# Two-layer transformer trunk: differential attention, retention, and routed mixture-of-experts

A Trainium2 kernel in raw Bass, and a series of changes to it. Each change is traced through the code, then its result is given.

SyncE streams weight tiles in the sequence given by `order` into twelve ring slots, counting arrivals in `landed` and awaiting `tiles_used` before it reloads a slot. TensorE forms the modulation rows, the projections, the attention or retention products and the expert products in eight PSUM banks, while ScalarE and VectorE evict the banks, apply norms and activations, and split operands into high and low parts. The Pool queue stores modulation rows to `mod_dram` and spreads them back over the partitions. Each layer ends with a loop over expert pairs, in which `npass` gives the number of passes for each pair. Named semaphores with running counts are the only order between engines.

## The inputs

The reference program's inputs, by name, type and shape:

~~~text
x: float32 [1, 256, 1024]
c: float32 [1, 1024]
norm_mix: float32 [2, 1024]
norm_ffn: float32 [2, 1024]
ada_w: float32 [2, 1024, 6144]
ada_b: float32 [2, 6144]
da_w_in: float32 [1, 1024, 3072]
da_w_out: float32 [1, 1024, 1024]
da_lq1: float32 [1, 64]
da_lk1: float32 [1, 64]
da_lq2: float32 [1, 64]
da_lk2: float32 [1, 64]
da_subln: float32 [1, 128]
ret_w_in: float32 [1, 1024, 6144]
ret_w_out: float32 [1, 2048, 1024]
ret_gn: float32 [1, 2048]
router_w: float32 [2, 1024, 64]
router_b: float32 [2, 64]
exp_w1: float32 [2, 64, 1024, 256]
exp_w3: float32 [2, 64, 1024, 256]
exp_w2: float32 [2, 64, 256, 1024]
sh_w1: float32 [2, 1024, 256]
sh_w3: float32 [2, 1024, 256]
sh_w2: float32 [2, 256, 1024]
final_norm: float32 [1024]
~~~

## The kernel

This version passes the check below. Parts that the changes do not touch are left out, as marked.

~~~python
import math
from contextlib import ExitStack
import concourse.bass as bass
from concourse import mybir
F32 = mybir.dt.float32
BF16 = mybir.dt.bfloat16
F32R = mybir.dt.float32r
I32 = mybir.dt.int32
ALU = mybir.AluOpType
ACT = mybir.ActivationFunctionType
AX_X = mybir.AxisListType.X
P = 128
EPS = 1e-6
RING = 12
TW = 2048
SLOTS = 64
DA_HEADS, DA_DH = 8, 64
RET_HEADS, RET_DK = 4, 256
GROUPS, TOPG, TOPK = 8, 4, 8
ROUTED_SCALE = 2.5
FAR = 1e30
LATER = [(1, s) for s in range(4)] + [(0, s) for s in range(2, 6)] + [(1, 4), (1, 5)]
AT_PROJ = [2, 5, 8, 11]
AT_ITEM = [1, 3, 6, 9, 11, 14]
def plan_stream():
    later = [[("ada", l, 4 * s + q) for q in range(4)] for l, s in LATER]
    order = [("ada", 0, i) for i in range(8)]
    for i in range(12):
        order.append(("mix_in", 0, i))
        if i in AT_PROJ:
            order += later[AT_PROJ.index(i)]
    order += sum(later[4:], [])
    order += [("mix_out", 0, i) for i in range(4)]
    order += [("shared", 0, i) for i in range(3)] + [("pad",)] * 2
    moe = {0: len(order)}
    order += [("expert", 0, i) for i in range(192)]
    order += [("mix_in", 1, i) for i in range(24)] + [("mix_out", 1, i) for i in range(8)]
    order += [("shared", 1, i) for i in range(3)] + [("pad",)]
    moe[1] = len(order)
    order += [("expert", 1, i) for i in range(192)]
    return order, moe
def trunk(nc, x, c, norm_mix, norm_ffn, ada_w, ada_b, da_w_in, da_w_out, da_lq1, da_lk1, da_lq2, da_lk2,
          da_subln, ret_w_in, ret_w_out, ret_gn, router_w, router_b, exp_w1, exp_w3, exp_w2,
          sh_w1, sh_w3, sh_w2, final_norm, out):
    _, T, D = x.shape
    TC, KD = T // P, D // P
    E = router_w.shape[2]
    PAIRS = E // 2
    NH = D // 512
    LAM_INIT = 0.8 - 0.6 * math.exp(-0.3 * 0)
    DEPTH = 2
    DA_ITEMS = 2 * DA_HEADS
    order, MOE0 = plan_stream()
    where = {key: n for n, key in enumerate(order) if key[0] != "pad"}
    loads = [sum(1 for m in range(n % RING, n + 1, RING) if order[m][0] != "pad") for n in range(len(order))]
    assert all(MOE0[l] % 3 == 0 for l in range(DEPTH))
    with ExitStack() as ctx:
        def sb(name, shape, dt=F32):
            return ctx.enter_context(nc.sbuf_tensor(name, shape, dt))
        def sb2(name, width):
            with nc.sbuf_tensor(name + "_r", [P, width], F32R) as as_f32r:
                pass
            return sb(name, [P, width]), as_f32r
        def sem(name):
            return ctx.enter_context(nc.semaphore(name))
        ring, ring_r = zip(*(sb2(f"ring{i}", 3 * TW) for i in range(RING // 3)))
        X = sb("X", [P, TC, D])
        HH, HH_r = sb2("HH", 2 * TC * D)
        h = HH[:, 0:TC * D].rearrange("p (c d) -> p c d", c=TC)
        hT_hi = HH_r[:, TC * D:].rearrange("p (k t) -> p k t", k=KD)
        mods, mods_r = sb2("mods", 6 * D)
        gains = mods[:, :].rearrange("p (s d) -> p s d", s=6)
# ... lines 73 to 100 left out
        banks = [ctx.enter_context(nc.psum_tensor(f"bank{i}", [P, 512], F32)) for i in range(8)]
        mod_dram = nc.dram_tensor("mod_dram", [DEPTH, 6, D], F32, kind="Internal").ap()
# ... lines 103 to 128 left out
                ("mix_out", 0): (arena_r[:, 4096:6144], arena_r[:, 10240:12288]),
                ("mix_out", 1): (mods_r[:, 3 * D:5 * D], arena_r[:, 8192:10240]),
                ("shared", 0): (arena_r[:, 10240:12288], arena_r[:, 3072:5120]),
                ("shared", 1): (arena_r[:, 10240:12288], arena_r[:, 3072:5120])}
        rw_hi = arena_r[:, 8192:9216].rearrange("p (k m) -> p k m", k=KD)
        rw_lo = arena_r[:, 9216:10240].rearrange("p (k m) -> p k m", k=KD)
        da_sq = arena[:, 2048:4096].rearrange("p (c h d) -> p c h d", c=TC, h=DA_HEADS)
        ret_junk = cb.rearrange("p k m -> p (k m)").bitcast(BF16)
        parts = arena[:, 0:3072].bitcast(BF16).rearrange("p (c r d) -> p c r d", c=TC, r=3)
        xg = arena[:, 8736:9760].rearrange("p (k n) -> p k n", k=KD)
        y = arena_r[:, 3072:5120].rearrange("p (r d) -> p r d", r=2)
        S = arena_r[:, 5120:5376]
        Pg = arena[:, 5376:5504].bitcast(BF16).rearrange("p (c n) -> p c n", c=TC)
# ... lines 142 to 201 left out
        U = [{n: sem(f"{n}{l}") for n in (
# ... lines 203 to 208 left out
        written = sem("written")
        def tile_src(key):
            kind, l, i = key
            if kind == "ada":
                s, q = i // 4, i % 4
                return ada_w[l].rearrange("(p k) n -> p k n", k=KD)[:, :, s * D + q * 256:s * D + q * 256 + 256]
            if kind == "mix_in":
                w = (da_w_in if l == 0 else ret_w_in)[0]
                return w.rearrange("(p k) n -> p k n", k=KD)[:, :, i * 256:(i + 1) * 256]
            if kind == "mix_out":
                w = (da_w_out if l == 0 else ret_w_out)[0]
                return w[i * 256:(i + 1) * 256, :].rearrange("(b p) n -> p b n", p=P)
            w = (sh_w1, sh_w3, sh_w2)[i][l]
            return w.rearrange("(p k) n -> p k n", k=KD) if i < 2 else w.rearrange("(p b) n -> p b n", b=2)
        def slot(n):
            return ring[n % RING // 3][:, (n % 3) * TW:(n % 3 + 1) * TW]
        def slot_r(n):
            return ring_r[n % RING // 3][:, (n % 3) * TW:(n % 3 + 1) * TW]
        def tile_in(n):
            return slot(n).rearrange("p (k n) -> p k n", k=KD)
        def tile_out(n):
            return slot(n).rearrange("p (b n) -> p b n", b=2)
        def arrived(eng, n):
            eng.wait_ge(landed[n % RING], 16 * loads[n])
        split = [("mix_in", 0, i) for i in range(12)] + [("mix_out", 0, i) for i in range(4)] + [("shared", 0, i) for i in range(2)]
        split += [("mix_in", 1, i) for i in range(24)] + [("mix_out", 1, i) for i in range(8)] + [("shared", 1, i) for i in range(2)]
        by_pool = [("shared", l, 1) for l in range(DEPTH)]
        by_dve = [key for key in split if key not in by_pool]
        def parts_of(key):
            kind, l, i = key
            hi, lo = high[kind, l][i % 2], slot_r(where[key])
            if kind == "mix_out":
                return [a.rearrange("p (b n) -> p b n", b=2) for a in (hi, lo)]
            return [a.rearrange("p (k n) -> p k n", k=KD) for a in (hi, lo)]
        block = ctx.enter_context(nc.Block())
        @block.sync
        def _(sp):
            def one(n):
                if n >= RING:
                    sp.wait_ge(tiles_used, n - RING + 1)
                sp.dma_start(tile_in(n) if order[n][0] != "mix_out" and order[n][0:3:2] != ("shared", 2) else tile_out(n),
                             tile_src(order[n])).then_inc(landed[n % RING], 16)
            at = 0
            for l in range(DEPTH):
                for n in range(at, MOE0[l]):
                    if order[n][0] != "pad":
                        one(n)
                with sp.Fori(0, PAIRS // 2) as it:
                    for t in range(RING):
                        n = MOE0[l] + t
                        e = it * 4 + t // 3
                        sp.wait_ge(tiles_used, it * RING + (n - RING + 1))
                        w = (exp_w1, exp_w3, exp_w2)[t % 3][l][bass.ds(e, 1), :, :]
                        if t % 3 < 2:
                            sp.dma_start(tile_in(n), w.rearrange("o (p k) n -> p (o k) n", k=KD)).then_inc(landed[n % RING], 16)
                        else:
                            sp.dma_start(tile_out(n), w.rearrange("o (p b) n -> p (o b) n", b=2)).then_inc(landed[n % RING], 16)
                at = MOE0[l] + 3 * E
        @block.gpsimd
        def _(pool):
            steps = [0]
            def step(ins):
                ins.then_inc(pool_step, 1)
                steps[0] += 1
                pool.wait_ge(pool_step, steps[0])
# ... lines 274 to 299 left out
            nc.gpsimd.memset(ret_s[:, :], 0.0).then_inc(pool_consts, 1)
            def store_rows(l, first, at, count):
                pool.wait_ge(rows_ready, at + count)
                for q in range(4):
                    pool.dma_start(mod_dram[l, first:first + count].rearrange("s (q n) -> q s n", q=4)[q:q + 1],
                                   mrow[32 * q:32 * q + 1, at:at + count, :]).then_inc(rows_stored, 16)
            def spread(l, first, count, done):
                for s in range(first, first + count):
                    pool.dma_start(gains[:, s, :], mod_dram[l, s:s + 1, :].broadcast_to([P, D])).then_inc(done, 16)
            def turn_mods(l, first):
                pool.dma_start(mod_T[:, l, first:first + 2, :],
                               mod_dram[l, first:first + 2].rearrange("s (p k) -> p s k", k=KD)
                               ).then_inc(mod_T_in[2 * l + first // 3], 16)
            for hd in range(RET_HEADS):
                nc.gpsimd.iota(decay[:, hd, :], pattern=[[1, T]], base=0, channel_multiplier=-1,
                               allow_small_or_imprecise_dtypes=True).then_inc(decay_arg, 1)
            pool.wait_ge(decay_exp, RET_HEADS)
            for hd in range(RET_HEADS):
                ins = nc.gpsimd.affine_select(out=decay[:, hd, :], in_=decay[:, hd, :], compare_op=ALU.is_ge, fill=0.0,
                                              base=0, pattern=[[1, T]], channel_multiplier=-1)
            ins.then_inc(decay_ready, 1)
            pool.wait_ge(proj_done, 12)
            nc.gpsimd.memset(HH[:, 2560:3840], 0.0).then_inc(rows_zero, 1)
            store_rows(1, 0, 0, 4)
            store_rows(0, 2, 4, 4)
# ... lines 325 to 333 left out
            for l in range(DEPTH):
# ... lines 335 to 340 left out
                pool.wait_ge(w_hi, split.index(key) + 1)
                nc.gpsimd.tensor_tensor(slot_r(where[key]), slot(where[key]), high["shared", l][1], ALU.subtract).then_inc(w_lo_pool, 1)
                pool.wait_ge(part_hi, l + 1)
                nc.gpsimd.tensor_tensor(h, h, parts[:, :, 0, :], ALU.subtract).then_inc(rest_ready, 1)
# ... lines 345 to 349 left out
                if l == 1:
                    pool.wait_ge(x_new, 6)
                    pool.dma_start(gains[:, 2, :], final_norm.rearrange("(a d) -> a d", a=1).broadcast_to([P, D])
                                   ).then_inc(last_gain, 16)
                pool.wait_ge(route_ready, l + 1)
                unit = pool.alloc_register(f"pool_unit{l}")
                pool.reg_mov(unit, 0)
# ... lines 357 to 376 left out
        def _(act):
# ... lines 378 to 384 left out
            def release(k):
                act.sem_inc(tiles_used, k)
            norms = [0]
            def norm_stats():
# ... lines 389 to 396 left out
                act.wait_ge(meansq, n + 1)
                nc.scalar.activation(rs[:, 0:TC], ss[:, 0:TC], ACT.Sqrt).then_inc(root, 1)
                norms[0] += 1
            def evict_hT():
                n = norms[0] - 1
                act.wait_ge(mod_T_in[n], 1 if n == 0 else 16)
                for m in (0, 2):
                    act.wait_ge(h_turned, 4 * n + m + 1)
                    for kk in range(2):
                        k = 2 * m + kk
                        ins = nc.scalar.activation(hT_full[:, k, :], banks[m][:, T * kk:T * kk + T], ACT.Identity,
                                                   scale=mod_T[:, n // 2, 3 * (n % 2) + 1, k:k + 1],
                                                   bias=mod_T[:, n // 2, 3 * (n % 2), k:k + 1])
                    ins.then_inc(hT_act, 1)
                for m in range(4):
                    if m % 2 == 0:
                        act.wait_ge(hT_act, 2 * n + m // 2 + 1)
                    else:
                        act.wait_ge(hT_dve, 2 * n + m // 2 + 1)
                    nc.scalar.copy(hT_hi[:, 2 * m:2 * m + 2, :], hT_full[:, 2 * m:2 * m + 2, :]).then_inc(hT_rounded, 1)
            def round_w(*key):
                if key in split:
                    arrived(act, where[key])
                    nc.scalar.copy(high[key[0:2]][key[2] % 2], slot(where[key])).then_inc(w_hi, 1)
# ... lines 421 to 427 left out
            for s in range(2):
                act.wait_ge(ada_done, s + 1)
                release(4)
            proj = [0]
            def evict_proj(dst, func=None):
                act.wait_ge(proj_done, proj[0] + 1)
                src = banks[3 + proj[0] % 4][:, :].rearrange("p (m t) -> p m t", m=2)
                if func is None:
                    nc.scalar.copy(dst, src).then_inc(proj_out, 1)
                else:
                    nc.scalar.activation(dst, src, func).then_inc(proj_out, 1)
                proj[0] += 1
                release(1)
            def mixer_out(l, tiles):
                for i in range(tiles):
                    act.wait_ge(out_done, (0 if l == 0 else 4) + i + 1)
                    release(1)
                    round_w("mix_out", l, i + 2)
            def moe(l):
# ... lines 447 to 460 left out
                release(MOE0[l] - where["shared", l, 2])
                act.wait_ge(route_ready, l + 1)
                u = U[l]
                unit = act.alloc_register(f"act_unit{l}")
                act.reg_mov(unit, 0)
                with act.Fori(0, PAIRS) as q:
                    n = act.value_load(npass[0:1, bass.ds(q, 1)], min_val=1, max_val=4)
                    with act.Fori(0, n) as i:
                        g = act.snap(unit, min_val=0, max_val=127)
                        act.wait_ge(u["gathered"], g * 2 + 1)
                        nc.scalar.copy(xg[:, 0:4, :], banks[2][:, :].rearrange("p (k n) -> p k n", k=4)).then_inc(u["xg_lo"], 1)
                        act.wait_ge(u["up_done"], g + 1)
                        nc.scalar.activation(sg[:, 0:256], banks[1][:, 0:256], ACT.Silu).then_inc(u["silu_done"], 1)
                        act.wait_ge(u["eh_turned"], g + 1)
# ... lines 475 to 478 left out
                        act.reg_add(unit, unit, 1)
            def evict_aT(n):
                act.wait_ge(a_turned, n + 1)
                W = P * (1 + n % 2)
                nc.scalar.copy(da_aT[:, n % 2, 0:1 + n % 2, :], banks[5 + n % 2][:, 0:W].rearrange("p (b q) -> p b q", q=P)
                               ).then_inc(aT_ready, 1)
            evict_hT()
            round_w("mix_in", 0, 0)
            act.dma_start(gn[:, :], ret_gn.rearrange("a (c p) -> p (a c)", p=P), allow_slow_non_contiguous=True
                          ).then_inc(late_consts_in, 16)
            for l in range(DEPTH):
                act.dma_start(rw[:, :, E * l:E * (l + 1)], router_w[l].rearrange("(p k) e -> p k e", k=KD)).then_inc(late_consts_in, 16)
                act.dma_start(rb[:, l, :], router_b[l:l + 1, :].broadcast_to([P, E])).then_inc(late_consts_in, 16)
# ... lines 492 to 498 left out
            for i in range(12):
# ... lines 500 to 506 left out
                if i in AT_PROJ:
                    act.wait_ge(ada_done, 2 + AT_PROJ.index(i) + 1)
                    release(4)
            act.wait_ge(rows_zero, 3)
# ... lines 511 to 514 left out
            for n in range(2 * DA_HEADS):
                W = P * (1 + n % 2)
                if n >= 2 and n - 2 in AT_ITEM:
                    act.wait_ge(ada_done, 6 + AT_ITEM.index(n - 2) + 1)
                    release(4)
                act.wait_ge(s_ready, n + 1)
                for m in range(2):
                    nc.scalar.activation(da_s[:, n % 2, m, 0:W], da_s[:, n % 2, m, 0:W], ACT.Exp, scale=0.125,
                                         bias=soft[:, 0, n, m:m + 1], accum_out=soft[:, 1, n, m:m + 1]).then_inc(exp_done, 1)
                if n >= 1:
                    evict_aT(n - 1)
            evict_aT(2 * DA_HEADS - 1)
            for k, at in enumerate(AT_ITEM):
                if at >= DA_ITEMS - 2:
                    act.wait_ge(ada_done, 6 + k + 1)
                    release(4)
            act.wait_ge(pv_done, DA_ITEMS)
            round_w("mix_out", 0, 0)
            act.wait_ge(o_meansq, 1)
            nc.scalar.activation(rs[:, :], ss[:, :], ACT.Sqrt).then_inc(o_root, 1)
            round_w("mix_out", 0, 1)
            for m in range(4):
                act.wait_ge(o_turned, m + 1)
                nc.scalar.activation(oT_full_at[0][:, 512 * m:512 * m + 512], banks[m][:, :], ACT.Copy, scale=subs[:, 0:1]
                                     ).then_inc(oT_full, 1)
            for m in range(4):
                act.wait_ge(oT_full, m + 1)
                nc.scalar.copy(da_oT[:, 512 * m:512 * m + 512], oT_full_at[0][:, 512 * m:512 * m + 512]).then_inc(oT_hi, 1)
# ... lines 543 to 556 left out
                    evict_proj(ret_sg[:, 2 * (i - 16):2 * (i - 16) + 2, :], ACT.Silu)
                round_w("mix_in", 1, i + 2)
            for n in range(2 * RET_HEADS):
                hd, qb = n // 2, n % 2
                act.wait_ge(pv_done, DA_ITEMS + n + 1)
                if n >= 1:
                    act.wait_ge(o_sumsq, n)
                nc.scalar.activation(ret_junk, banks[5 + n % 2][:, :], ACT.Square, accum_out=ss[:, n:n + 1]
                                     ).then_inc(o_sumsq, 1)
                nc.scalar.copy(ret_o[:, qb, hd, :], banks[5 + n % 2][:, :]).then_inc(o_ready, 1)
            act.wait_ge(o_meansq, 2)
            nc.scalar.activation(rs[:, 0:8], ss[:, 0:8], ACT.Sqrt).then_inc(o_root, 1)
            round_w("mix_out", 1, 0)
            for g in range(4):
# ... lines 571 to 582 left out
        def _(pe):
            def ada(l, s, bank):
                tiles = [where["ada", l, 4 * s + q] for q in range(4)]
                for n in tiles:
                    arrived(pe, n)
                for k in range(KD):
                    for q in range(4):
                        ins = nc.tensor.matmul(bank[32 * q:32 * q + 32, :],
                                               cb[:, k, :], tile_in(tiles[q])[:, k, :], start=(k == 0), stop=(k == KD - 1))
                ins.then_inc(ada_done, 1)
            norms = [0]
            def turn_h():
                pe.wait_ge(h_ready, TC * (norms[0] + 1))
                for m in range(4):
                    for kk in range(2):
                        for tc in range(TC):
                            ins = nc.tensor.transpose(
                                banks[m][:, T * kk + P * tc:T * kk + P * tc + P],
                                h[:, tc, :].rearrange("t (p k) -> t k p", k=KD)[:, 2 * m + kk, :], ident[:, :])
                    ins.then_inc(h_turned, 1)
                norms[0] += 1
            def hT_there():
                pe.wait_ge(hT_split, 4 * norms[0])
            def product(out, a, b, first, last):
                for i, (x1, x2) in enumerate(((0, 0), (0, 1), (1, 0))):
                    ins = nc.tensor.matmul(out, a[x1], b[x2], start=(first and i == 0), stop=(last and i == 2),
                                           skip_group_check=True)
                return ins
            def w_there(*key):
                if key in by_dve:
                    pe.wait_ge(w_lo, by_dve.index(key) + 1)
                else:
                    pe.wait_ge(w_lo_pool, by_pool.index(key) + 1)
            hTs = (hT_hi, hT_lo)
            proj = [0]
            def project(l, i, token_major):
# ... lines 619 to 630 left out
                proj[0] += 1
            def mix_out(l, tiles, src):
                for i in range(tiles):
                    w_there("mix_out", l, i)
                    ws = parts_of(("mix_out", l, i))
                    pe.wait_ge(oT_split, (i + 1 if l == 0 else 4 + i // 2 + 1))
                    for b in range(2):
                        for tc in range(TC):
# ... lines 639 to 644 left out
            def moe(l):
# ... lines 646 to 684 left out
                def combine(tc, last=False):
                    for hf in range(NH):
                        for r in range(2):
                            ins = nc.tensor.matmul(banks[4 + NH * tc + hf][:, :], S[:, P * tc:P * tc + P],
                                                   y[:, r, 512 * hf:512 * hf + 512], start=False, stop=(last and r == 1),
                                                   skip_group_check=True)
                    return ins
                pe.wait_ge(parts_ready, l + 1)
                pe.wait_ge(route_ready, l + 1)
                unit = pe.alloc_register(f"pe_unit{l}")
                pe.reg_mov(unit, 0)
                with pe.Fori(0, PAIRS // 2) as it:
                    for pair in range(2):
                        t0 = MOE0[l] + 6 * pair
                        s0 = [(t0 + 3 * j) % RING for j in range(2)]
                        w13 = [ring[s0[j] // 3][:, 0:2 * TW].rearrange("p (w k n) -> p k w n", w=2, k=KD) for j in range(2)]
                        w2 = [tile_out(t0 + 3 * j + 2) for j in range(2)]
                        def arrived_now(t):
                            pe.wait_ge(landed[(t0 + t) % RING], it * 16 + 16 * loads[t0 + t])
                        n = pe.value_load(npass[0:1, bass.ds(it * 2 + pair, 1)], min_val=1, max_val=4)
                        with pe.Fori(0, n):
                            g = pe.snap(unit, min_val=0, max_val=127)
                            pe.wait_ge(u["onehot_ready"], g + 1)
# ... lines 708 to 728 left out
                            pe.wait_ge(u["bank1_read"], g + 1)
                            for k in range(KD):
                                if k % 4 == 0:
                                    pe.wait_ge(u["xg_lo" if k == 0 else "xg_hi"], g + 1)
                                for j in range(2):
                                    if k == 0:
                                        arrived_now(3 * j)
                                        arrived_now(3 * j + 1)
                                    ins = nc.tensor.matmul(banks[1][SLOTS * j:SLOTS * (j + 1), :],
                                                           xg[:, k, SLOTS * j:SLOTS * (j + 1)], w13[j][:, k, :, :],
                                                           start=(k == 0), stop=(k == KD - 1))
                            ins.then_inc(u["up_done"], 1)
                            combine(0)
                            pe.wait_ge(u["eh_ready"], g + 1)
# ... lines 743 to 745 left out
                            combine(1).then_inc(u["combined"], 1)
                            pe.wait_ge(u["ehT_ready"], g + 1)
                            for hf in range(NH):
                                for b in range(2):
                                    for j in range(2):
                                        if hf == 0 and b == 0:
                                            arrived_now(3 * j + 2)
                                        ins = nc.tensor.matmul(banks[hf][SLOTS * j:SLOTS * (j + 1), :],
                                                               ehT[:, b, SLOTS * j:SLOTS * (j + 1)],
                                                               w2[j][:, b, 512 * hf:512 * hf + 512], start=(b == 0), stop=(b == 1))
                                ins.then_inc(u["down0" if hf == 0 else "down1"], 1)
                            pe.reg_add(unit, unit, 1)
                total = pe.snap(unit, min_val=PAIRS, max_val=128)
# ... lines 759 to 775 left out
            def later(k):
                if k >= 2:
                    pe.wait_ge(bank_rows_read, k - 1)
                ada(*LATER[k], banks[7 * (1 - k % 2)][:, 0:256])
# ... lines 780 to 785 left out
            def scores(n):
                hd, qb = n // 2, n % 2
                if n >= 2:
                    pe.wait_ge(s_ready, n - 1)
                for m in range(2):
                    ins = nc.tensor.matmul(banks[1 + 2 * (n % 2) + m][:, 0:P * (1 + qb)],
                                           qT[64 * m:64 * m + 64, hd, P * qb:P * qb + P],
                                           kT[64 * m:64 * m + 64, hd, 0:P * (1 + qb)], start=True, stop=True)
                ins.then_inc(scored, 1)
            def turn_a(n):
                pe.wait_ge(a_ready, n + 1)
                if n >= 2:
                    pe.wait_ge(o_ready, n - 1)
                for kb in range(1 + n % 2):
                    ins = nc.tensor.transpose(banks[5 + n % 2][:, P * kb:P * kb + P], da_a[:, n % 2, P * kb:P * kb + P], ident[:, :])
                ins.then_inc(a_turned, 1)
            def attend(n):
                hd, qb = n // 2, n % 2
                pe.wait_ge(aT_ready, n + 1)
                for kb in range(1 + qb):
                    ins = nc.tensor.matmul(banks[5 + n % 2][:, T:T + P], da_aT[:, n % 2, kb, :], da_v[:, kb, P * hd:P * hd + P],
                                           start=(kb == 0), stop=(kb == qb))
                ins.then_inc(pv_done, 1)
# ... lines 809 to 820 left out
            pe.wait_ge(o_normed, 1)
            pe.wait_ge(bank_rows_read, len(LATER))
            for m in range(4):
                for hh in range(2):
# ... lines 825 to 834 left out
            def ret_scores(hd):
                if hd >= 2:
                    pe.wait_ge(s_ready, DA_ITEMS + hd - 1)
                bank = banks[hd % 2]
                for kk in range(2):
                    nc.tensor.matmul(bank[:, 0:T], kT[:, 2 * hd + kk, 0:P], qT[:, 2 * hd + kk, :], start=(kk == 0), stop=(kk == 1))
                for kk in range(2):
                    ins = nc.tensor.matmul(bank[:, T:T + P], kT[:, 2 * hd + kk, P:T], qT[:, 2 * hd + kk, P:T],
                                           start=(kk == 0), stop=(kk == 1))
                ins.then_inc(scored, 1)
            def ret_attend(hd):
                pe.wait_ge(s_ready, DA_ITEMS + hd + 1)
                v = [ret_v[:, jb, 512 * hd:512 * hd + 512] for jb in range(2)]
                if hd >= 1:
                    pe.wait_ge(o_ready, DA_ITEMS + 2 * hd - 1)
                nc.tensor.matmul(banks[5][:, :], ret_s[:, 0:P], v[0], start=True, stop=True).then_inc(pv_done, 1)
                if hd >= 1:
                    pe.wait_ge(o_ready, DA_ITEMS + 2 * hd)
                nc.tensor.matmul(banks[6][:, :], ret_s[:, P:T], v[0], start=True, stop=False)
                nc.tensor.matmul(banks[6][:, :], ret_s[:, T:T + P], v[1], start=False, stop=True).then_inc(pv_done, 1)
# ... lines 855 to 871 left out
        def _(dve):
            steps = [0]
            def step(ins):
                ins.then_inc(dve_step, 1)
                steps[0] += 1
                dve.wait_ge(dve_step, steps[0])
# ... lines 878 to 884 left out
            def norm_root(last=False):
                n = norms[0]
                dve.wait_ge(sumsq, TC * (n + 1))
                nc.vector.tensor_scalar(ss[:, 0:TC], ss[:, 0:TC], 1.0 / D, EPS, ALU.mult, ALU.add).then_inc(meansq, 1)
                dve.wait_ge(root, n + 1)
                step(nc.vector.reciprocal(rs[:, 0:TC], rs[:, 0:TC]))
                if not last:
                    for tc in range(TC):
                        nc.vector.tensor_scalar(h[:, tc, :], X[:, tc, :], rs[:, tc:tc + 1], None, ALU.mult).then_inc(h_ready, 1)
                norms[0] += 1
            def evict_hT():
                n = norms[0] - 1
                dve.wait_ge(mod_T_in[n], 1 if n == 0 else 16)
                for m in (1, 3):
                    dve.wait_ge(h_turned, 4 * n + m + 1)
                    for kk in range(2):
                        k = 2 * m + kk
                        ins = nc.vector.tensor_scalar(hT_full[:, k, :], banks[m][:, T * kk:T * kk + T],
                                                      mod_T[:, n // 2, 3 * (n % 2) + 1, k:k + 1],
                                                      mod_T[:, n // 2, 3 * (n % 2), k:k + 1], ALU.mult, ALU.add)
                    ins.then_inc(hT_dve, 1)
                for m in range(4):
                    dve.wait_ge(hT_rounded, 4 * n + m + 1)
                    nc.vector.tensor_tensor(hT_lo[:, 2 * m:2 * m + 2, :], hT_full[:, 2 * m:2 * m + 2, :],
                                            hT_hi[:, 2 * m:2 * m + 2, :], ALU.subtract).then_inc(hT_split, 1)
            def low_part(*key):
                dve.wait_ge(w_hi, split.index(key) + 1)
                nc.vector.tensor_tensor(slot_r(where[key]), slot(where[key]),
                                        high[key[0:2]][key[2] % 2], ALU.subtract).then_inc(w_lo, 1)
            def update_x(gate, done, at):
                for tc in range(TC):
                    dve.wait_ge(done, at[tc])
                    for hf in range(NH):
                        ins = nc.vector.tensor_tensor(h[:, tc, 512 * hf:512 * hf + 512], banks[4 + NH * tc + hf][:, :],
                                                      gains[:, gate, 512 * hf:512 * hf + 512], ALU.mult)
                    step(ins)
                    ins = nc.vector.tensor_tensor(X[:, tc, :], X[:, tc, :], h[:, tc, :], ALU.add).then_inc(x_new, 1)
            def moe(l):
# ... lines 923 to 925 left out
                dve.wait_ge(h_turned, 4 * norms[0])
                dve.wait_ge(gate_and_moe_mods, 64 if l == 0 else 112)
                for tc in range(TC):
                    ins = nc.vector.tensor_tensor(h[:, tc, :], h[:, tc, :], gains[:, 4, :], ALU.mult)
# ... lines 930 to 980 left out
                nc.vector.tensor_tensor(shT, sg.rearrange("p (b t) -> p b t", b=2),
                                        banks[1][:, :].rearrange("p (b t) -> p b t", b=2), ALU.mult).then_inc(sh_ready, 1)
                dve.wait_ge(ranks_done, l + 1)
                nc.vector.scalar_tensor_tensor(out=choice, in0=banks[3][:, 0:TC * E].rearrange("p (c e) -> p c e", c=TC),
# ... lines 985 to 991 left out
                nc.vector.scalar_tensor_tensor(out=npass, in0=cmax, scalar=3.0 * SLOTS, in1=npf, op0=ALU.is_gt, op1=ALU.add
                                               ).then_inc(route_ready, 1)
                dve.wait_ge(route_ready, l + 1)
                unit = dve.alloc_register(f"dve_unit{l}")
                dve.reg_mov(unit, 0)
                with dve.Fori(0, PAIRS) as q:
                    n = dve.value_load(npass[0:1, bass.ds(q, 1)], min_val=1, max_val=4)
                    with dve.Fori(0, n):
# ... lines 1000 to 1010 left out
                        nc.vector.scalar_tensor_tensor(out=eh.rearrange("p b n -> p n b"),
                                                       in0=banks[1][:, 256:512].rearrange("p (n b) -> p n b", b=2),
                                                       scalar=w_slot, in1=sg[:, 0:256].rearrange("p (n b) -> p n b", b=2),
                                                       op0=ALU.mult, op1=ALU.mult).then_inc(u["eh_ready"], 1)
                        dve.wait_ge(u["combined"], g + 1)
                        nc.vector.tensor_copy(S, banks[3][:, 0:T]).then_inc(u["S_ready"], 1)
                        for hf in range(NH):
                            dve.wait_ge(u["y_hi"], g * 2 + hf + 1)
                            nc.vector.tensor_tensor(y[:, 1, 512 * hf:512 * hf + 512], banks[hf][:, :],
                                                    y[:, 0, 512 * hf:512 * hf + 512], ALU.subtract
                                                    ).then_inc(u[f"bank{hf}_read"], 1)
                        dve.reg_add(unit, unit, 1)
                    dve.sem_inc(tiles_used, 6)
                update_x(5, routed_done, (2 * l + 1, 2 * l + 2))
            norm_root()
            dve.wait_ge(lam_exp, 1)
            step(nc.vector.tensor_tensor(nlam[:, :], lexp[:, 1:2], lexp[:, 0:1], ALU.subtract))
            step(nc.vector.tensor_scalar(nlam[:, :], nlam[:, :], -LAM_INIT, None, ALU.add))
            dve.wait_ge(rows0_in, 16 * 8)
            dve.wait_ge(ada_done, 2)
            step(nc.vector.tensor_tensor(mrow0[:, 1, :], banks[4][:, 256:512], brow0[:, 1, :], ALU.add))
            nc.vector.scalar_tensor_tensor(out=mrow0[:, 1, :], in0=mrow0[:, 1, :], scalar=1.0, in1=nrow0[:, 0, :],
                                           op0=ALU.add, op1=ALU.mult).then_inc(row0_ready, 1)
            nc.vector.tensor_tensor(mrow0[:, 0, :], banks[4][:, 0:256], brow0[:, 0, :], ALU.add).then_inc(row0_ready, 1)
            dve.wait_ge(rows0_turned, 1)
            nc.vector.tensor_copy(mod_T[:, 0, 0:2, :], banks[5][:, 0:2 * KD].rearrange("p (s k) -> p s k", s=2)
                                  ).then_inc(mod_T_in[0], 1)
            evict_hT()
            def later_rows(k):
                l, sec = LATER[k]
                if k == 0:
                    dve.wait_ge(rowsB_in, 16 * 12)
                if k == 4:
                    dve.wait_ge(rowsA_in, 16 * 8)
                bias = browA[:, sec - 2, :] if l == 0 else browB[:, sec, :]
                dve.wait_ge(ada_done, 2 + k + 1)
                ins = nc.vector.tensor_tensor(mrow[:, k, :], banks[7 * (1 - k % 2)][:, 0:256], bias, ALU.add)
                ins.then_inc(bank_rows_read, 1)
                dve.wait_ge(bank_rows_read, k + 1)
                if sec % 3 == 1:
                    gain = nrowA[:, 0, :] if l == 0 else nrowB[:, sec // 3, :]
                    nc.vector.scalar_tensor_tensor(out=mrow[:, k, :], in0=mrow[:, k, :], scalar=1.0, in1=gain,
                                                   op0=ALU.add, op1=ALU.mult).then_inc(rows_ready, 1)
                else:
                    dve.sem_inc(rows_ready, 1)
# ... lines 1056 to 1060 left out
            def finish_a(n):
                W = P * (1 + n % 2)
                dve.wait_ge(exp_done, 2 * n + 2)
                step(nc.vector.reciprocal(soft[:, 2, n, :], soft[:, 1, n, :]))
                step(nc.vector.tensor_tensor(soft[:, 2, n, 1:2], soft[:, 2, n, 1:2], nlam[:, :], ALU.mult))
                if n >= 2:
                    dve.wait_ge(a_turned, n - 1)
                step(nc.vector.tensor_scalar(da_a[:, n % 2, 0:W], da_s[:, n % 2, 0, 0:W], soft[:, 2, n, 0:1], None, ALU.mult))
                nc.vector.scalar_tensor_tensor(out=da_a[:, n % 2, 0:W], in0=da_s[:, n % 2, 1, 0:W], scalar=soft[:, 2, n, 1:2],
                                               in1=da_a[:, n % 2, 0:W], op0=ALU.mult, op1=ALU.add).then_inc(a_ready, 1)
            def keep_o(n):
                dve.wait_ge(pv_done, n + 1)
                nc.vector.tensor_copy(da_o[:, n % 2, n // 2, :], banks[5 + n % 2][:, T:T + P]).then_inc(o_ready, 1)
            for n in range(DA_ITEMS):
                hd, qb = n // 2, n % 2
                W = P * (1 + qb)
# ... lines 1077 to 1085 left out
                step(nc.vector.tensor_reduce(soft[:, 0, n, :], sn, AX_X, ALU.max))
                nc.vector.tensor_scalar(soft[:, 0, n, :], soft[:, 0, n, :], -0.125, None, ALU.mult).then_inc(s_ready, 1)
                if n >= 3:
                    keep_o(n - 3)
                if n >= 1:
                    finish_a(n - 1)
                if n >= 2 and n - 2 in AT_ITEM:
                    later_rows(4 + AT_ITEM.index(n - 2))
            finish_a(DA_ITEMS - 1)
            for n in range(DA_ITEMS - 3, DA_ITEMS):
                keep_o(n)
            for k, at in enumerate(AT_ITEM):
                if at >= DA_ITEMS - 2:
                    later_rows(4 + k)
            dve.wait_ge(o_ready, DA_ITEMS)
            for tc in range(TC):
                ins = nc.vector.tensor_tensor(da_sq[:, tc], da_o[:, tc], da_o[:, tc], ALU.mult)
            step(ins)
            step(nc.vector.tensor_reduce(ss[:, :], da_sq.rearrange("p c h d -> p (c h) d"), AX_X, ALU.add))
            nc.vector.tensor_scalar(ss[:, :], ss[:, :], 1.0 / P, EPS, ALU.mult, ALU.add).then_inc(o_meansq, 1)
            dve.wait_ge(o_root, 1)
            step(nc.vector.reciprocal(rs[:, :], rs[:, :]))
            o2 = da_o.rearrange("p c h d -> p (c h) d")
            nc.vector.tensor_tensor(o2, o2, rs[:, :].unsqueeze(2).to_broadcast([P, 2 * DA_HEADS, P]), ALU.mult
                                    ).then_inc(o_normed, 1)
            low_part("mix_out", 0, 0)
            low_part("mix_out", 0, 1)
            for m in range(4):
                dve.wait_ge(oT_hi, m + 1)
                nc.vector.tensor_tensor(oT_lo[0][:, 512 * m:512 * m + 512], oT_full_at[0][:, 512 * m:512 * m + 512],
                                        da_oT[:, 512 * m:512 * m + 512], ALU.subtract).then_inc(oT_split, 1)
            low_part("mix_out", 0, 2)
# ... lines 1118 to 1127 left out
            for hd in range(RET_HEADS):
                dve.wait_ge(scored, DA_ITEMS + hd + 1)
                if hd >= 1:
                    dve.wait_ge(pv_done, DA_ITEMS + 2 * hd)
                nc.vector.scalar_tensor_tensor(out=ret_s[:, 0:T], in0=banks[hd % 2][:, 0:T], scalar=RET_DK ** -0.5,
                                               in1=decay[:, hd, :], op0=ALU.mult, op1=ALU.mult)
                nc.vector.scalar_tensor_tensor(out=ret_s[:, T:T + P], in0=banks[hd % 2][:, T:T + P], scalar=RET_DK ** -0.5,
                                               in1=decay[:, hd, 0:P], op0=ALU.mult, op1=ALU.mult).then_inc(s_ready, 1)
            dve.wait_ge(o_sumsq, 2 * RET_HEADS)
            nc.vector.tensor_scalar(ss[:, 0:8], ss[:, 0:8], 1.0 / 512, EPS, ALU.mult, ALU.add).then_inc(o_meansq, 1)
            dve.wait_ge(o_root, 2)
            step(nc.vector.reciprocal(rs[:, 0:8], rs[:, 0:8]))
            dve.wait_ge(o_ready, DA_ITEMS + 2 * RET_HEADS)
            for n in range(2 * RET_HEADS):
                ins = nc.vector.tensor_scalar(ret_o[:, n % 2, n // 2, :], ret_o[:, n % 2, n // 2, :], rs[:, n:n + 1], None, ALU.mult)
# ... lines 1143 to 1164 left out
            for tc in range(TC):
                nc.vector.scalar_tensor_tensor(out=h[:, tc, :], in0=X[:, tc, :], scalar=rs[:, tc:tc + 1], in1=gains[:, 2, :],
                                               op0=ALU.mult, op1=ALU.mult).then_inc(h_ready, 1)
_INS = ["x", "c", "norm_mix", "norm_ffn", "ada_w", "ada_b", "da_w_in", "da_w_out", "da_lq1", "da_lk1", "da_lq2",
        "da_lk2", "da_subln", "ret_w_in", "ret_w_out", "ret_gn", "router_w", "router_b", "exp_w1", "exp_w3",
        "exp_w2", "sh_w1", "sh_w3", "sh_w2", "final_norm"]
_OUTS = [((1, 256, 1024), "float32")]
def kernel(**inputs):
# ... lines 1173 to 1178 left out
    for name in _INS:
        a = _np.ascontiguousarray(inputs[name])
        arrays[f"in_{name}_dram"] = a
        args.append(nc.dram_tensor(f"in_{name}_dram", a.shape, _mybir.dt.from_np(a.dtype), kind="ExternalInput").ap())
    for i, (shape, dtype) in enumerate(_OUTS):
        dt = _mybir.dt.from_np(_np.dtype(dtype))
        args.append(nc.dram_tensor(f"out_{i}_dram", shape, dt, kind="ExternalOutput").ap())
# ... lines 1186 to 1190 left out
~~~

## The check

Each version is built for the chip and then run in the instruction-level simulator with its race detector on. The run must end, and the outputs must be finite and agree with the reference within bounds. A version can fail by a data race (a PSUM bank conflict among them), a semaphore race, a deadlock, NaN or inf, wrong values, a read of memory that it has not written, or a refusal by the build. The simulator fills memory that was never written with NaN and refuses most reads of bytes that still belong to an earlier tile.

## Change 1, to the kernel above

~~~diff
--- before.py
+++ after.py
@@ -21,7 +21,7 @@
 FAR = 1e30
 LATER = [(1, s) for s in range(4)] + [(0, s) for s in range(2, 6)] + [(1, 4), (1, 5)]
 AT_PROJ = [2, 5, 8, 11]
-AT_ITEM = [1, 3, 6, 9, 11, 14]
+AT_ITEM = [1, 3, 6, 9, 12, 15]
 def plan_stream():
     later = [[("ada", l, 4 * s + q) for q in range(4)] for l, s in LATER]
     order = [("ada", 0, i) for i in range(8)]
@@ -132,7 +132,7 @@
                 ("shared", 1): (arena_r[:, 10240:12288], arena_r[:, 3072:5120])}
         rw_hi = arena_r[:, 8192:9216].rearrange("p (k m) -> p k m", k=KD)
         rw_lo = arena_r[:, 9216:10240].rearrange("p (k m) -> p k m", k=KD)
-        da_sq = arena[:, 2048:4096].rearrange("p (c h d) -> p c h d", c=TC, h=DA_HEADS)
+        da_junk = HH[:, 3840:4096].rearrange("p (b d) -> p b d", b=2)
         ret_junk = cb.rearrange("p k m -> p (k m)").bitcast(BF16)
         parts = arena[:, 0:3072].bitcast(BF16).rearrange("p (c r d) -> p c r d", c=TC, r=3)
         xg = arena[:, 8736:9760].rearrange("p (k n) -> p k n", k=KD)
@@ -482,6 +482,13 @@
                 W = P * (1 + n % 2)
                 nc.scalar.copy(da_aT[:, n % 2, 0:1 + n % 2, :], banks[5 + n % 2][:, 0:W].rearrange("p (b q) -> p b q", q=P)
                                ).then_inc(aT_ready, 1)
+            def square_o(n):
+                act.wait_ge(o_ready, n + 1)
+                if n >= 2:
+                    act.wait_ge(o_sumsq, n - 1)
+                nc.scalar.activation(da_junk[:, n % 2, :], da_o[:, n % 2, n // 2, :], ACT.Square,
+                                     accum_out=ss[:, DA_HEADS * (n % 2) + n // 2:DA_HEADS * (n % 2) + n // 2 + 1]
+                                     ).then_inc(o_sumsq, 1)
             evict_hT()
             round_w("mix_in", 0, 0)
             act.dma_start(gn[:, :], ret_gn.rearrange("a (c p) -> p (a c)", p=P), allow_slow_non_contiguous=True
@@ -523,16 +530,18 @@
                                          bias=soft[:, 0, n, m:m + 1], accum_out=soft[:, 1, n, m:m + 1]).then_inc(exp_done, 1)
                 if n >= 1:
                     evict_aT(n - 1)
+                if n >= 4:
+                    square_o(n - 4)
             evict_aT(2 * DA_HEADS - 1)
-            for k, at in enumerate(AT_ITEM):
-                if at >= DA_ITEMS - 2:
-                    act.wait_ge(ada_done, 6 + k + 1)
-                    release(4)
+            for n in range(DA_ITEMS - 4, DA_ITEMS):
+                square_o(n)
             act.wait_ge(pv_done, DA_ITEMS)
             round_w("mix_out", 0, 0)
             act.wait_ge(o_meansq, 1)
             nc.scalar.activation(rs[:, :], ss[:, :], ACT.Sqrt).then_inc(o_root, 1)
             round_w("mix_out", 0, 1)
+            act.wait_ge(ada_done, 2 + len(LATER))
+            release(4)
             for m in range(4):
                 act.wait_ge(o_turned, m + 1)
                 nc.scalar.activation(oT_full_at[0][:, 512 * m:512 * m + 512], banks[m][:, :], ACT.Copy, scale=subs[:, 0:1]
@@ -560,7 +569,7 @@
                 hd, qb = n // 2, n % 2
                 act.wait_ge(pv_done, DA_ITEMS + n + 1)
                 if n >= 1:
-                    act.wait_ge(o_sumsq, n)
+                    act.wait_ge(o_sumsq, DA_ITEMS + n)
                 nc.scalar.activation(ret_junk, banks[5 + n % 2][:, :], ACT.Square, accum_out=ss[:, n:n + 1]
                                      ).then_inc(o_sumsq, 1)
                 nc.scalar.copy(ret_o[:, qb, hd, :], banks[5 + n % 2][:, :]).then_inc(o_ready, 1)
@@ -1094,20 +1103,15 @@
             finish_a(DA_ITEMS - 1)
             for n in range(DA_ITEMS - 3, DA_ITEMS):
                 keep_o(n)
-            for k, at in enumerate(AT_ITEM):
-                if at >= DA_ITEMS - 2:
-                    later_rows(4 + k)
             dve.wait_ge(o_ready, DA_ITEMS)
-            for tc in range(TC):
-                ins = nc.vector.tensor_tensor(da_sq[:, tc], da_o[:, tc], da_o[:, tc], ALU.mult)
-            step(ins)
-            step(nc.vector.tensor_reduce(ss[:, :], da_sq.rearrange("p c h d -> p (c h) d"), AX_X, ALU.add))
+            dve.wait_ge(o_sumsq, DA_ITEMS)
             nc.vector.tensor_scalar(ss[:, :], ss[:, :], 1.0 / P, EPS, ALU.mult, ALU.add).then_inc(o_meansq, 1)
             dve.wait_ge(o_root, 1)
             step(nc.vector.reciprocal(rs[:, :], rs[:, :]))
             o2 = da_o.rearrange("p c h d -> p (c h) d")
             nc.vector.tensor_tensor(o2, o2, rs[:, :].unsqueeze(2).to_broadcast([P, 2 * DA_HEADS, P]), ALU.mult
                                     ).then_inc(o_normed, 1)
+            later_rows(len(LATER) - 1)
             low_part("mix_out", 0, 0)
             low_part("mix_out", 0, 1)
             for m in range(4):
@@ -1133,7 +1137,7 @@
                                                in1=decay[:, hd, :], op0=ALU.mult, op1=ALU.mult)
                 nc.vector.scalar_tensor_tensor(out=ret_s[:, T:T + P], in0=banks[hd % 2][:, T:T + P], scalar=RET_DK ** -0.5,
                                                in1=decay[:, hd, 0:P], op0=ALU.mult, op1=ALU.mult).then_inc(s_ready, 1)
-            dve.wait_ge(o_sumsq, 2 * RET_HEADS)
+            dve.wait_ge(o_sumsq, DA_ITEMS + 2 * RET_HEADS)
             nc.vector.tensor_scalar(ss[:, 0:8], ss[:, 0:8], 1.0 / 512, EPS, ALU.mult, ALU.add).then_inc(o_meansq, 1)
             dve.wait_ge(o_root, 2)
             step(nc.vector.reciprocal(rs[:, 0:8], rs[:, 0:8]))
~~~

The change moves the squaring of `da_o` and its row sums from VectorE to per-item `square_o` calls on ScalarE, and moves the last `later_rows` and its ada release past the norm. Two things are to be checked: whether `HH[:, 3840:4096]` holds nothing live while `da_junk` is written, and whether the relocated `later_rows` and `release(4)` leave every wait on `bank_rows_read` and `tiles_used` satisfiable.

`HH` holds 4096 columns and `hT_hi` is its upper 2048, so `da_junk` covers the k = 7 slice. The projections read that slice, and ScalarE's loop over the twelve of them, with `proj_done` awaited in `evict_proj`, precedes the item loop. The next `evict_hT` writes it. VectorE awaits `o_sumsq` of 16 before `o_meansq`, which ScalarE awaits, so all sixteen squares are over by then. Item n reuses the half of item n - 2 after `o_sumsq` n - 1. Pool's memset of `HH` ends at column 3840, and no printed view of `HH` other than `hT_hi` reaches the slice, so nothing live is overwritten.

`AT_ITEM` entries 1, 3, 6, 9 and 12 release inside the loop, so `tiles_used` reaches 8 + 12 + 16 + 20 = 56. Loads through position 66 need only 55. Position 69 needs 58, and the moved `release(4)` gives 60 after `ada_done` 12.

The twelfth ada needs `bank_rows_read` 8. `later_rows(4)` to `later_rows(8)` bring the count to 9. `later_rows(9)` follows the `o_normed` increment, waits on no transpose, and makes the 10 that TensorE awaits.

Verdict: it passes the check.

Result: the version passed the check.

## Change 2, on top of change 1

~~~diff
--- before.py
+++ after.py
@@ -1111,7 +1111,6 @@
             o2 = da_o.rearrange("p c h d -> p (c h) d")
             nc.vector.tensor_tensor(o2, o2, rs[:, :].unsqueeze(2).to_broadcast([P, 2 * DA_HEADS, P]), ALU.mult
                                     ).then_inc(o_normed, 1)
-            later_rows(len(LATER) - 1)
             low_part("mix_out", 0, 0)
             low_part("mix_out", 0, 1)
             for m in range(4):
~~~

The change removes the VectorE call `later_rows(len(LATER) - 1)` that follows the increment of `o_normed`. Two things are to be checked: whether `bank_rows_read` still reaches the `len(LATER)` that TensorE awaits before the output transposes, and whether every row of `mrow` that is stored to `mod_dram` is still computed and counted in `rows_ready`.

Each `later_rows(k)` adds one to `bank_rows_read` and then waits for k + 1, so `later_rows(4)` stands on four earlier counts. VectorE's item loop calls k = 4 to 8, for `AT_ITEM` entries 1, 3, 6, 9 and 12. Entry 15 never equals n - 2, since n ends at 15. The removed call was k = 9, so the count stops at 9.

TensorE passes `o_normed` and parks at `pe.wait_ge(bank_rows_read, len(LATER))`, which asks for 10. The output transposes stand behind it. ScalarE does its `release(4)` and parks on `o_turned` 1. `oT_full` and `oT_hi` then stay unmade, so VectorE finishes two `low_part` calls and parks on `oT_hi` 1. No parked engine can supply the tenth count.

`LATER[9]` is (1, 5), so `mrow[:, 9, :]` is never formed and `rows_ready` also ends at 9. A store that covers position 9 would wait for 10. That second fault cannot release TensorE, which stops the whole layer first: a deadlock.

Verdict: it deadlocks.

Result: the version deadlocked.

~~~text
DeadlockException: Deadlock detected!
simulate(): machine quiescent with 51 timeline(s) still parked — deadlock:
  core 0 I-2614: parked on DeviceAcquire { device: Engine { engine: PE, component: WAIT_STAGE }, role: OTHER, parts: DeviceParts { mask: 65535, mode: 0 } }
  core 0 I-2614: parked on SemWait { wait: SyncWait { sync_type: semaphore, id: 126, ant_name: Some("bank_rows_read"), wait_mode: sem_ge_imm, wait_value: Some(10), wait_reg: None }, receive_overhead_ns: 29 }
  core 0 I-2615: parked on DeviceAcquire { device: Engine { engine: PE, component: WAIT_STAGE }, role: OTHER, parts: DeviceParts { mask: 65535, mode: 0 } }
  core 0 I-2616: parked on DeviceAcquire { device: Engine { engine: PE, component: WAIT_STAGE }, role: OTHER, parts: DeviceParts { mask: 65535, mode: 0 } }
[cut]
~~~

## Change 3, on top of change 1

~~~diff
--- before.py
+++ after.py
@@ -569,7 +569,7 @@
                 hd, qb = n // 2, n % 2
                 act.wait_ge(pv_done, DA_ITEMS + n + 1)
                 if n >= 1:
-                    act.wait_ge(o_sumsq, DA_ITEMS + n)
+                    act.wait_ge(o_sumsq, n)
                 nc.scalar.activation(ret_junk, banks[5 + n % 2][:, :], ACT.Square, accum_out=ss[:, n:n + 1]
                                      ).then_inc(o_sumsq, 1)
                 nc.scalar.copy(ret_o[:, qb, hd, :], banks[5 + n % 2][:, :]).then_inc(o_ready, 1)
~~~

The change lowers the `o_sumsq` count that ScalarE awaits before each retention `ACT.Square` from `DA_ITEMS + n` to `n`. Two things are to be checked: whether each write of `ret_junk` is ordered after the previous item's write of it, and whether the awaited value accounts for the `o_sumsq` increments that `square_o` has already made.

All eight retention items write their squares to the same `ret_junk`, a view of `cb`. Item 1 also waits for `pv_done` 18, which TensorE signals after the `banks[6]` product of head 0. With `hd` at 0, `ret_attend` skips both of its `o_ready` waits, so 18 says nothing about item 0's Square. ScalarE starts instructions in order, but the Trainium skill's ScalarE page says that back-to-back ACTIVATEs overlap. Only the `o_sumsq` wait could order the two writes.

`square_o` raises `o_sumsq` once for each of 16 attention items, and VectorE awaits that 16 before the `o_meansq` that ScalarE then awaits. The retention loop therefore begins at 16. The lowered wait asks for 1 to 7 and is met on arrival, whatever the retention squares have done.

Item 1's write of `cb` is thus unordered with item 0's, which is a data race. The wanted sums go to separate columns of `ss` and no printed line reads the squares back, so the scratch overlap breaks the detector's rule, and the printed code shows no value that it spoils.

Verdict: it fails with a data race.

Result: the version failed with a data race.

~~~text
RaceCondition: Single-core race (core 0)
WRITE(cb) without proper synchronization with prior op WRITE(cb) which is Activation instruction #397, but this WRITE is only synchronized with Activation instructions through #396.
Prior Instruction I-1179 : ACT Activation wait:S[pv_done]>=17 out=[dt.bfloat16@cb_set:[[512, 128], [1, 512]], dt.float32@ss_set:[[16, 128], [1, 1]]] in=[dt.float32@bank5_set:[[512, 128], [1, 512]], 0, 1, 0] func=ActivationFunctionType.Square  update:S[o_sumsq]++1
Current Instruction I-1183 : ACT Activation wait:S[o_sumsq]>=1 out=[dt.bfloat16@cb_set:[[512, 128], [1, 512]], dt.float32@ss_set+1:[[16, 128], [1, 1]]] in=[dt.float32@bank6_set:[[512, 128], [1, 512]], 0, 1, 0] func=ActivationFunctionType.Square  update:S[o_sumsq]++1
~~~

## Change 4, on top of change 1

~~~diff
--- before.py
+++ after.py
@@ -31,7 +31,7 @@
             order += later[AT_PROJ.index(i)]
     order += sum(later[4:], [])
     order += [("mix_out", 0, i) for i in range(4)]
-    order += [("shared", 0, i) for i in range(3)] + [("pad",)] * 2
+    order += [("shared", 0, i) for i in range(3)] + [("pad",)]
     moe = {0: len(order)}
     order += [("expert", 0, i) for i in range(192)]
     order += [("mix_in", 1, i) for i in range(24)] + [("mix_out", 1, i) for i in range(8)]
@@ -53,7 +53,7 @@
     order, MOE0 = plan_stream()
     where = {key: n for n, key in enumerate(order) if key[0] != "pad"}
     loads = [sum(1 for m in range(n % RING, n + 1, RING) if order[m][0] != "pad") for n in range(len(order))]
-    assert all(MOE0[l] % 3 == 0 for l in range(DEPTH))
+    assert all(MOE0[l] % 2 == 0 for l in range(DEPTH))
     with ExitStack() as ctx:
         def sb(name, shape, dt=F32):
             return ctx.enter_context(nc.sbuf_tensor(name, shape, dt))
@@ -63,7 +63,7 @@
             return sb(name, [P, width]), as_f32r
         def sem(name):
             return ctx.enter_context(nc.semaphore(name))
-        ring, ring_r = zip(*(sb2(f"ring{i}", 3 * TW) for i in range(RING // 3)))
+        ring, ring_r = zip(*(sb2(f"ring{i}", 2 * TW) for i in range(RING // 2)))
         X = sb("X", [P, TC, D])
         HH, HH_r = sb2("HH", 2 * TC * D)
         h = HH[:, 0:TC * D].rearrange("p (c d) -> p c d", c=TC)
@@ -221,9 +221,9 @@
             w = (sh_w1, sh_w3, sh_w2)[i][l]
             return w.rearrange("(p k) n -> p k n", k=KD) if i < 2 else w.rearrange("(p b) n -> p b n", b=2)
         def slot(n):
-            return ring[n % RING // 3][:, (n % 3) * TW:(n % 3 + 1) * TW]
+            return ring[n % RING // 2][:, (n % 2) * TW:(n % 2 + 1) * TW]
         def slot_r(n):
-            return ring_r[n % RING // 3][:, (n % 3) * TW:(n % 3 + 1) * TW]
+            return ring_r[n % RING // 2][:, (n % 2) * TW:(n % 2 + 1) * TW]
         def tile_in(n):
             return slot(n).rearrange("p (k n) -> p k n", k=KD)
         def tile_out(n):
@@ -243,26 +243,42 @@
         block = ctx.enter_context(nc.Block())
         @block.sync
         def _(sp):
-            def one(n):
-                if n >= RING:
-                    sp.wait_ge(tiles_used, n - RING + 1)
-                sp.dma_start(tile_in(n) if order[n][0] != "mix_out" and order[n][0:3:2] != ("shared", 2) else tile_out(n),
-                             tile_src(order[n])).then_inc(landed[n % RING], 16)
+            def load(n, src):
+                out_rows = order[n][0] == "mix_out" or order[n][0:3:2] == ("shared", 2)
+                sp.dma_start(tile_out(n) if out_rows else tile_in(n), src).then_inc(landed[n % RING], 16)
+            def load_expert(l, t, e):
+                n = MOE0[l] + t
+                w = (exp_w1, exp_w3, exp_w1, exp_w3, exp_w2, exp_w2)[t % 6][l][bass.ds(e + (0, 0, 1, 1, 0, 1)[t % 6], 1), :, :]
+                if t % 6 < 4:
+                    sp.dma_start(tile_in(n), w.rearrange("o (p k) n -> p (o k) n", k=KD)).then_inc(landed[n % RING], 16)
+                else:
+                    sp.dma_start(tile_out(n), w.rearrange("o (p b) n -> p (o b) n", b=2)).then_inc(landed[n % RING], 16)
+            units = [sp.alloc_register(f"sp_units{l}") for l in range(DEPTH)]
+            def pair_used(l, t, q):
+                if t == 0:
+                    sp.reg_add(units[l], units[l], sp.value_load(npass[0:1, bass.ds(q, 1)], min_val=1, max_val=4))
+                if t in (0, 4):
+                    sp.wait_ge(U[l]["up_done" if t == 0 else "down1"], sp.snap(units[l], min_val=1, max_val=128))
             at = 0
             for l in range(DEPTH):
-                for n in range(at, MOE0[l]):
-                    if order[n][0] != "pad":
-                        one(n)
-                with sp.Fori(0, PAIRS // 2) as it:
+                for n in range(at, MOE0[l] + RING):
+                    m = n - RING
+                    if m >= 0 and order[m][0] == "expert":
+                        pair_used(l - 1, (n - at) % 6, PAIRS - 2 + (n - at) // 6)
+                    if order[n][0] == "pad":
+                        continue
+                    if m >= 0 and order[m][0] != "expert":
+                        sp.wait_ge(tiles_used, sum(order[i][0] != "expert" for i in range(m + 1)))
+                    if n < MOE0[l]:
+                        load(n, tile_src(order[n]))
+                    else:
+                        load_expert(l, n - MOE0[l], 2 * ((n - MOE0[l]) // 6))
+                sp.wait_ge(route_ready, l + 1)
+                sp.reg_mov(units[l], 0)
+                with sp.Fori(0, PAIRS // 2 - 1) as it:
                     for t in range(RING):
-                        n = MOE0[l] + t
-                        e = it * 4 + t // 3
-                        sp.wait_ge(tiles_used, it * RING + (n - RING + 1))
-                        w = (exp_w1, exp_w3, exp_w2)[t % 3][l][bass.ds(e, 1), :, :]
-                        if t % 3 < 2:
-                            sp.dma_start(tile_in(n), w.rearrange("o (p k) n -> p (o k) n", k=KD)).then_inc(landed[n % RING], 16)
-                        else:
-                            sp.dma_start(tile_out(n), w.rearrange("o (p b) n -> p (o b) n", b=2)).then_inc(landed[n % RING], 16)
+                        pair_used(l, t % 6, it * 2 + t // 6)
+                        load_expert(l, t, it * 4 + 4 + 2 * (t // 6))
                 at = MOE0[l] + 3 * E
         @block.gpsimd
         def _(pool):
@@ -705,9 +721,8 @@
                 with pe.Fori(0, PAIRS // 2) as it:
                     for pair in range(2):
                         t0 = MOE0[l] + 6 * pair
-                        s0 = [(t0 + 3 * j) % RING for j in range(2)]
-                        w13 = [ring[s0[j] // 3][:, 0:2 * TW].rearrange("p (w k n) -> p k w n", w=2, k=KD) for j in range(2)]
-                        w2 = [tile_out(t0 + 3 * j + 2) for j in range(2)]
+                        w13 = [ring[(t0 + 2 * j) % RING // 2][:, :].rearrange("p (w k n) -> p k w n", w=2, k=KD) for j in range(2)]
+                        w2 = [tile_out(t0 + 4 + j) for j in range(2)]
                         def arrived_now(t):
                             pe.wait_ge(landed[(t0 + t) % RING], it * 16 + 16 * loads[t0 + t])
                         n = pe.value_load(npass[0:1, bass.ds(it * 2 + pair, 1)], min_val=1, max_val=4)
@@ -1029,7 +1044,6 @@
                                                     y[:, 0, 512 * hf:512 * hf + 512], ALU.subtract
                                                     ).then_inc(u[f"bank{hf}_read"], 1)
                         dve.reg_add(unit, unit, 1)
-                    dve.sem_inc(tiles_used, 6)
                 update_x(5, routed_done, (2 * l + 1, 2 * l + 2))
             norm_root()
             dve.wait_ge(lam_exp, 1)
~~~

The change lays the ring out in two-tile buffers, loads each expert pair as four up tiles then two down tiles, and paces SyncE by `up_done` and `down1`. Two things are to be checked: whether the `arrived_now` indices cover each tile of `w13` and `w2` before its first matmul, and whether `pair_used` and the non-expert `tiles_used` counts hold each load until its slot is free.

A pair now loads w1 and w3 of both experts as t = 0 to 3, then w2 as 4 and 5. `w13[0]` reads 0 and 1 after waits on both. `w13[1]` reads 2 and 3 after waits on 3 and 4. Tile 2 is issued before tile 3 on SyncE's queue, and both have 128 as slowest dimension, so each uses all 16 engines. The Trainium skill's DMA page says that an engine's semaphore increment lands after all its earlier writes, so tile 3's full count covers tile 2. `w2[0]` reads 4, already awaited, and `w2[1]` reads 5 after `arrived_now(5)`.

`MOE0` becomes 68 and 296. VectorE's expert increments are gone, and the non-expert thresholds sum only non-expert positions, so the two agree.

Two pairs fill twelve slots. `pair_used` adds `npass` and awaits that total in `up_done` before t = 0 and in `down1` before t = 4. TensorE counts each once per pass, and matmuls complete in order. Pairs 30 and 31 are checked at the next layer's first twelve loads.

Verdict: it passes the check.

Result: the version passed the check.

## Change 5, on top of change 1

~~~diff
--- before.py
+++ after.py
@@ -1137,7 +1137,7 @@
                                                in1=decay[:, hd, :], op0=ALU.mult, op1=ALU.mult)
                 nc.vector.scalar_tensor_tensor(out=ret_s[:, T:T + P], in0=banks[hd % 2][:, T:T + P], scalar=RET_DK ** -0.5,
                                                in1=decay[:, hd, 0:P], op0=ALU.mult, op1=ALU.mult).then_inc(s_ready, 1)
-            dve.wait_ge(o_sumsq, DA_ITEMS + 2 * RET_HEADS)
+            dve.wait_ge(o_sumsq, 2 * RET_HEADS)
             nc.vector.tensor_scalar(ss[:, 0:8], ss[:, 0:8], 1.0 / 512, EPS, ALU.mult, ALU.add).then_inc(o_meansq, 1)
             dve.wait_ge(o_root, 2)
             step(nc.vector.reciprocal(rs[:, 0:8], rs[:, 0:8]))
~~~

The change lowers the `o_sumsq` count that VectorE awaits before scaling the retention sums in `ss` from `DA_ITEMS + 2 * RET_HEADS` to `2 * RET_HEADS`. Two things are to be checked: whether that count implies that all eight retention `accum_out` writes to `ss` have landed, and whether the `o_meansq` increment that follows lets ScalarE take its root only of finished values.

Sixteen `square_o` calls have brought `o_sumsq` to 16 before VectorE reaches the retention loop, since it awaited `DA_ITEMS` before the first `o_meansq`. The lowered wait asks for 2 * 4 = 8, so it holds nothing.

What remains is VectorE's last loop wait, at hd = 3, for `pv_done` 16 + 6 = 22. TensorE makes that count after `ret_attend(2)` has awaited `o_ready` 20, so the copies of retention items 0 to 3 are done. Items 4 to 7 are not covered. Items 6 and 7 even need products that `ret_attend(3)` starts only after `s_ready` 20, which VectorE signals just ahead of the scaling.

The scaling reads and rewrites `ss[:, 0:8]` while ScalarE's `accum_out` writes columns 4 to 7: a data race, first at column 4. The `o_meansq` increment then makes 2 regardless. ScalarE's Sqrt may take columns whose raw sums landed after the scaling, without 1/512 and `EPS`, so values on a chip are at risk too.

Verdict: it fails with a data race.

Result: the version failed with a data race.

~~~text
RaceCondition: Single-core race (core 0)
READ(ss) without proper synchronization with prior op WRITE(ss) which is Activation instruction #405, but this READ is only synchronized with Activation instructions through #404.
Prior Instruction I-1195 : ACT Activation wait:S[o_sumsq]>=20 out=[dt.bfloat16@cb_set:[[512, 128], [1, 512]], dt.float32@ss_set+4:[[16, 128], [1, 1]]] in=[dt.float32@bank5_set:[[512, 128], [1, 512]], 0, 1, 0] func=ActivationFunctionType.Square  update:S[o_sumsq]++1
[cut]
~~~

## Change 6, on top of change 4

~~~diff
--- before.py
+++ after.py
@@ -756,8 +756,8 @@
                                     pe.wait_ge(u["xg_lo" if k == 0 else "xg_hi"], g + 1)
                                 for j in range(2):
                                     if k == 0:
-                                        arrived_now(3 * j)
-                                        arrived_now(3 * j + 1)
+                                        arrived_now(2 * j)
+                                        arrived_now(2 * j + 1)
                                     ins = nc.tensor.matmul(banks[1][SLOTS * j:SLOTS * (j + 1), :],
                                                            xg[:, k, SLOTS * j:SLOTS * (j + 1)], w13[j][:, k, :, :],
                                                            start=(k == 0), stop=(k == KD - 1))
@@ -1044,6 +1044,7 @@
                                                     y[:, 0, 512 * hf:512 * hf + 512], ALU.subtract
                                                     ).then_inc(u[f"bank{hf}_read"], 1)
                         dve.reg_add(unit, unit, 1)
+                    dve.sem_inc(tiles_used, 6)
                 update_x(5, routed_done, (2 * l + 1, 2 * l + 2))
             norm_root()
             dve.wait_ge(lam_exp, 1)
~~~

The change sets the up-projection waits to `arrived_now(2 * j)` and `arrived_now(2 * j + 1)` and restores VectorE's `sem_inc(tiles_used, 6)` after each expert pair. Two things are to be checked: whether the waits before the down matmuls cover both tiles of `w2`, and whether `tiles_used` agrees with SyncE's thresholds, which sum only non-expert entries of `order`.

`w2[j]` is `tile_out(t0 + 4 + j)`, so the down matmuls read tiles 4 and 5 of the pair. The up matmuls now await tiles 0, 1, 2 and 3. Before the first down matmul, with hf, b and j all 0, the code calls `arrived_now(3 * j + 2)`, which is tile 2 again. `arrived_now(5)` comes only ahead of j = 1.

For the first pair t0 is 68. Tile 4 is position 72, slot 0, the seventh load of that slot, so its arrival takes `landed[0]` to 112. TensorE awaits slot 10 instead. Tiles 4 and 5 are issued after tile 3, so no count awaited so far covers them. The first down matmul can read slot 0 while the w2 load writes it: a data race on the first buffer, real on a chip too.

The restored `sem_inc(tiles_used, 6)` is a second fault. After 32 pairs it adds 192, lifting 68 to 260, while layer 1's non-expert thresholds run from 69 to 104, so those loads are not held. That comes a layer later than the first down matmul.

Verdict: it fails with a data race.

Result: the version failed with a data race.

~~~text
RaceCondition: Single-core race (core 0)
READ(ring0) without proper synchronization with prior op WRITE(ring0) that updates landed0 to 112, but this READ only waited on landed0 >= 96. The prior op is SDMA packets on HWDGE queue of SP (qSPDynamicHW) engines 0,1,2,3,4,5,6,7,8,9,10,11,12,13,14,15 (#71 on engine 0).
Prior Instruction I-183 :  SP DMACopy wait:S[tiles_used]>=61 out=[dt.float32@ring0_set:[[4096, 128], [1, 2048]]] in=[dt.float32@in_exp_w2_dram_set:[[2048, 128], [1, 2048]]] queue=qSPDynamicHW mode=Copy oob_is_err=True cce_op=AluOpType.bypass single_packet=False ant_dge_precooked=True  update:S[landed0]+=16
[cut]
~~~

## Change 7, on top of change 4

~~~diff
--- before.py
+++ after.py
@@ -756,8 +756,8 @@
                                     pe.wait_ge(u["xg_lo" if k == 0 else "xg_hi"], g + 1)
                                 for j in range(2):
                                     if k == 0:
-                                        arrived_now(3 * j)
-                                        arrived_now(3 * j + 1)
+                                        arrived_now(2 * j)
+                                        arrived_now(2 * j + 1)
                                     ins = nc.tensor.matmul(banks[1][SLOTS * j:SLOTS * (j + 1), :],
                                                            xg[:, k, SLOTS * j:SLOTS * (j + 1)], w13[j][:, k, :, :],
                                                            start=(k == 0), stop=(k == KD - 1))
@@ -773,7 +773,7 @@
                                 for b in range(2):
                                     for j in range(2):
                                         if hf == 0 and b == 0:
-                                            arrived_now(3 * j + 2)
+                                            arrived_now(4 + j)
                                         ins = nc.tensor.matmul(banks[hf][SLOTS * j:SLOTS * (j + 1), :],
                                                                ehT[:, b, SLOTS * j:SLOTS * (j + 1)],
                                                                w2[j][:, b, 512 * hf:512 * hf + 512], start=(b == 0), stop=(b == 1))
~~~

The change renumbers TensorE's expert waits to `arrived_now(2 * j)` and `arrived_now(2 * j + 1)` for the up matmuls and `arrived_now(4 + j)` for the down matmuls. Two things are to be checked: whether these indices name exactly the tiles that `w13` and `w2` read, and whether the `up_done` and `down1` thresholds in `pair_used` hold each reload until the slot's last pass has read it.

`load_expert` places w1 and w3 of the first expert at t = 0 and 1, of the second at 2 and 3, and the two w2 at 4 and 5. `w13[j]` spans tiles 2j and 2j + 1, and both are awaited at k = 0 before that j's first matmul. `w2[j]` is tile 4 + j, awaited at hf = 0, b = 0. Twelve tiles per trip over twelve slots give each slot one load, so the threshold rises by 16 per trip. Position 72 is slot 0's seventh load, which gives 112 on trip 0 and 128 on trip 1. The waits name exactly the tiles read.

Reloads come two pairs later. At t = 0 `pair_used` adds `npass` of pair q to `units[l]` and awaits that total in `up_done`; at t = 4 it awaits the same total in `down1`.

TensorE counts `up_done` after the last k = 7 matmul and `down1` after the hf = 1 matmuls, once per pass. Matmuls complete in program order, so every pass of pair q has read the slots of a group before that group is reloaded.

Verdict: it passes the check.

Result: the version passed the check.

## Change 8, on top of change 1

~~~diff
--- before.py
+++ after.py
@@ -540,8 +540,6 @@
             act.wait_ge(o_meansq, 1)
             nc.scalar.activation(rs[:, :], ss[:, :], ACT.Sqrt).then_inc(o_root, 1)
             round_w("mix_out", 0, 1)
-            act.wait_ge(ada_done, 2 + len(LATER))
-            release(4)
             for m in range(4):
                 act.wait_ge(o_turned, m + 1)
                 nc.scalar.activation(oT_full_at[0][:, 512 * m:512 * m + 512], banks[m][:, :], ACT.Copy, scale=subs[:, 0:1]
~~~

The change removes from the ScalarE stream the wait for the last `ada_done` count and the `release(4)` that follows `round_w("mix_out", 0, 1)`. Two things are to be checked: whether every later SyncE wait on `tiles_used` can be met with the releases that remain, and whether no `ring` slot of the last ada tiles is reloaded before TensorE has read it.

ScalarE's releases stand at 8 + 12 + 16 + 20 = 56 after the item loop, and the last four ada tiles are now never counted. SyncE needs 55 for position 66, the last before the experts. Four `mix_out` releases make 60, and `release(MOE0[l] - where["shared", l, 2])` carries the count to 65 where it was 69.

The expert load t of trip 0 waits for 58 + t, so pair p needs 63 + 6p. VectorE adds 6 per finished pair, so 65 + 6p is there. In layer 1, `mix_in` tile i needs 250 + i against 65 + 192 + i = 257 + i. Its experts need 291 + 6p against 293 + 6p. Every wait can be met.

The last ada tiles hold positions 56 to 59. Position 68 is a pad, and 69 to 71 wait for 58 to 60, counts that now come from `mix_out` after `out_done`. Those products follow the transposes, which await `bank_rows_read` 10, and `later_rows(9)` counts that after `ada_done` 12. TensorE has read the slots by then.

Verdict: it passes the check.

Result: the version passed the check.
